# Hybrid layer: state-space branch, windowed attention, gated feed-forward, gated embedding

A Trainium2 kernel in Tile, and a series of changes to it. Each change is traced through the code, then its result is given.

The kernel runs 256 tokens of width 2048 through one layer, forming each product with its large weight matrices from three matmuls on high and low parts. The middle of the layer is a list of 176 `steps`, each multiplying two 128-row weight tiles into a PSUM pair from `acc_pair`. In step `i`, `run` loads weights for step `i + 8`, copies the high part for `i + 3`, issues the step's matmuls, wakes sleeping generators, and then subtracts the low part for `i + 3`. State-space, rotary and attention work lives in those generators, whose `yield` counts say at which step they go on. The written order under `tc.manual_schedule()` and the slots of small tagged pools (three for `yp`, two for `mid`, six for `w`) decide what waits for what.

## The inputs

The reference program's inputs, by name, type and shape:

~~~text
x: float32 [1, 256, 2048]
p: float32 [1, 1, 256, 256]
positions: int32 [1, 256]
attn_norm_g: float32 [1, 2048]
w_in: float32 [1, 2048, 8224]
conv_w: float32 [1, 4, 3072]
conv_b: float32 [1, 3072]
dt_bias: float32 [1, 32]
a_log: float32 [1, 32]
d_skip: float32 [1, 32]
ssm_norm_g: float32 [1, 2048]
q_norm_g: float32 [1, 64]
k_norm_g: float32 [1, 64]
sinks: float32 [1, 32]
w_out: float32 [1, 4096, 2048]
ffn_norm_g: float32 [1, 2048]
w_up: float32 [1, 2048, 11264]
ffn_conv_w: float32 [1, 3, 11264]
ffn_conv_b: float32 [1, 11264]
w_down: float32 [1, 5632, 2048]
ple_norm_g: float32 [1, 2048]
w_ple_gate: float32 [1, 2048, 2048]
w_ple_proj: float32 [1, 256, 2048]
ple_post_g: float32 [1, 2048]
~~~

## The kernel

This version passes the check below.

~~~python
import math
from contextlib import ExitStack
from fractions import Fraction
import numpy as np
import concourse.bass as bass
import concourse.tile as tile
from concourse import mybir
from concourse._compat import with_exitstack
F32 = mybir.dt.float32
F32R = mybir.dt.float32r
I32 = mybir.dt.int32
U16 = mybir.dt.uint16
AF = mybir.ActivationFunctionType
ALU = mybir.AluOpType
AX = mybir.AxisListType
PSUM = bass.MemoryType.PSUM
P = 128
T = 256
NB = T // P
D = 2048
KT = D // P
EPS = 1e-6
NC = 512
KG = 4
KW = 2
WB = 4
WR = 6
LINE = 512
HD = 64
ROPE = 16
HALF = ROPE // 2
THETA = 500000.0
NEG = -3.0e38
DFF = 5632
NPAIR = DFF // NC
SEGS = [2, 2, 2, 2, 2, 1]
PI = Fraction("3.14159265358979323846264338327950288419716939937510582097494459230781640628620899")
ROUND = 12582912.0
def _parts(value, *bits):
    out = []
    for n in bits:
        head = Fraction(round(value * 2**n), 2**n)
        out.append(float(head))
        value -= head
    return out + [float(np.float32(float(value)))]
def _turns(value):
    t = value / (2 * PI)
    return _parts(t - round(t), 13, 26)
@with_exitstack
def hybrid_layer(
    ctx: ExitStack,
    tc: tile.TileContext,
    x,
    xT,
    pT,
    pos,
    gains,
    ssm_cw,
    ffn_cw,
    rows,
    ppg,
    w_in,
    w_dt,
    w_out,
    w_up,
    w_down,
    w_pg,
    w_pe,
    out,
):
    nc = tc.nc
    V, S, G, PE = nc.vector, nc.scalar, nc.gpsimd, nc.tensor
    lead = ctx.enter_context(tc.tile_pool(name="lead", bufs=1)).tile([P, 480], F32, tag="lead", name="lead")
    wp = ctx.enter_context(tc.tile_pool(name="wp", bufs=WB))
    act = ctx.enter_context(tc.tile_pool(name="act", bufs=1))
    const = ctx.enter_context(tc.tile_pool(name="const", bufs=1))
    small = ctx.enter_context(tc.tile_pool(name="small", bufs=2))
    ps_acc = ctx.enter_context(tc.tile_pool(name="ps_acc", bufs=2, space=PSUM))
    ps_tr = ctx.enter_context(tc.tile_pool(name="ps_tr", bufs=2, space=PSUM))
    ms_ = ExitStack()
    ps_ms = ms_.enter_context(tc.tile_pool(name="ps_ms", bufs=2, space=PSUM))
    uid = [0]
    def nm(s):
        uid[0] += 1
        return f"{s}_{uid[0]}"
    sizes = {}
    def sb(pool, shape, tag, dt=F32, bufs=None):
        kw = {} if bufs is None else {"bufs": bufs}
        size = math.prod(shape[1:]) * (2 if dt in (mybir.dt.bfloat16, U16) else 4)
        tags = sizes.setdefault(pool.id, {})
        tags[tag] = max(tags.get(tag, 0), -(-size // 32) * 32 * (bufs or pool.bufs))
        return pool.tile(shape, dt, tag=tag, name=nm(tag), **kw)
    def fill(pool):
        n = -sum(sizes[pool.id].values()) % LINE
        if n:
            G.memset(sb(pool, [P, n // 4], "fill", bufs=1), 0.0)
    def acc_pair():
        return [ps_acc.tile([P, NC], F32, tag=f"acc{b}", name=nm(f"acc{b}")) for b in range(NB)]
    def tr_tile():
        return ps_tr.tile([P, NC], F32, tag="tr", name=nm("tr"))
    def ms_tile():
        return ps_ms.tile([P, NC], F32, tag="ms", name=nm("ms"))
    hp = ctx.enter_context(tc.tile_pool(name="hp", bufs=1))
    hres = [sb(hp, [P, D], f"h{b}") for b in range(NB)]
    mix = ExitStack()
    yp_ = mix.enter_context(tc.tile_pool(name="yp", bufs=3))
    xin_ = ExitStack()
    xin = xin_.enter_context(tc.tile_pool(name="xin", bufs=1))
    gn = sb(const, [P, 4 * KT], "gains")
    nc.scalar.dma_start(gn, gains)
    def load_first(k, pieces=1):
        xt = sb(xin, [P, T], "xt", bufs=6)
        nc.sync.dma_start(xt, xT[:, k, :])
        w = sb(wp, [P, KW, NC], "w", bufs=WR)
        n = KW // pieces
        for c in range(0, KW, n):
            cs = slice(c, c + n)
            nc.sync.dma_start(w[:, cs, :], w_in[cs, k // KW, :, (k % KW) * NC : (k % KW + 1) * NC].rearrange("c p n -> p c n"))
        return w, xt
    first = [load_first(0, KW), load_first(1, KW)]
    ps = ms_tile()
    one = nc.const_aps.tensor(1.0, [P, NC], mybir.dt.bfloat16)
    for _ in range(8):
        PE.matmul(ps, lhsT=one[:, :P], rhs=one, start=True, stop=True)
    ident = sb(const, [P, P], "ident")
    V.memset(ident, 1.0)
    G.affine_select(out=ident, in_=ident, compare_op=ALU.is_equal, fill=0.0, base=0, pattern=[[-1, P]], channel_multiplier=1)
    triu = sb(const, [P, P], "triu")
    sel = sb(const, [64, 32], "sel")
    V.tensor_tensor(out=sel, in0=ident[:64, :32], in1=ident[:64, 32:64], op=ALU.add)
    V.memset(triu, 1.0)
    G.affine_select(out=triu, in_=triu, compare_op=ALU.is_ge, fill=0.0, base=0, pattern=[[1, P]], channel_multiplier=-1)
    band = sb(const, [P, 2 * P], "band")
    V.memset(band, 0.0)
    G.affine_select(out=band[:, :P], in_=band[:, :P], compare_op=ALU.is_gt, fill=NEG, base=0, pattern=[[1, P]], channel_multiplier=-1)
    G.affine_select(out=band[:, P:], in_=band[:, P:], compare_op=ALU.is_ge, fill=NEG, base=0, pattern=[[-1, P]], channel_multiplier=1)
    nhalf = sb(const, [P, 16], "nhalf")
    V.memset(nhalf, -0.5)
    G.memset(lead, 0.0)
    junk = sb(const, [P, 1], "junk")
    S.copy(junk, nhalf[:, :1])
    scw = sb(const, [P, 24 * 5], "scw")
    rw = sb(const, [P, 256], "rows")
    dtb, alog, dsk, sink = (rw[:, i * 32 : (i + 1) * 32] for i in range(4))
    qg, kg_ = rw[:, 128:192], rw[:, 192:256]
    g_attn, g_ffn, g_ple, g_ssm = (gn[:, i * KT : (i + 1) * KT] for i in range(4))
    posi = sb(const, [P, NB], "posi", I32)
    def rstd(ss, n, cols, tag):
        t = sb(small, [P, cols], "rs_t")
        V.tensor_scalar(t, ss, 1.0 / n, EPS, op0=ALU.mult, op1=ALU.add)
        r = sb(small, [P, cols], tag)
        G.tensor_tensor(out=r, in0=t, in1=nhalf[:, :cols], op=ALU.pow)
        return r
    def split(src, hi, lo, scale=None):
        if scale is None:
            S.copy(hi, src)
            V.tensor_tensor(out=lo, in0=src, in1=hi.bitcast(F32), op=ALU.subtract)
        else:
            S.activation(out=hi, in_=src, func=AF.Copy, scale=scale)
            V.scalar_tensor_tensor(out=lo, in0=src, scalar=scale, in1=hi.bitcast(F32), op0=ALU.mult, op1=ALU.subtract)
    def load_w(src, kt=KW, pieces=1):
        w = sb(wp, [P, KW, NC], "w", bufs=WR)
        wh = sb(wp, [P, KW, NC], "wh", F32R)
        wl = sb(wp, [P, KW, NC], "wl", F32R)
        n = kt * NC // pieces
        w2, wh2, wl2 = (t.rearrange("p a b -> p (a b)") for t in (w, wh, wl))
        for i in range(pieces):
            s = slice(i * n, (i + 1) * n)
            nc.sync.dma_start(w2[:, s], src[:, s])
            split(w2[:, s], wh2[:, s], wl2[:, s])
        return wh, wl
    def products(acc, lhs, w, k0, kt, total, apart=False):
        wh, wl = w
        order = [(i, b) for i in range(kt) for b in range(NB)]
        if apart:
            order.sort(key=lambda ib: ib[1])
        for i, b in order:
            k = k0 + i
            hi, lo = lhs(k, b)
            PE.matmul(acc[b], lhsT=hi, rhs=wh[:, i, :], start=(k == 0), stop=False)
            PE.matmul(acc[b], lhsT=hi, rhs=wl[:, i, :], start=False, stop=False)
            PE.matmul(acc[b], lhsT=lo, rhs=wh[:, i, :], start=False, stop=(k == total - 1))
    def gemm(acc, lhs, srcs):
        for s, src in enumerate(srcs):
            products(acc, lhs, load_w(src), s * KW, KW, len(srcs) * KW, s == len(srcs) - 1)
    class Lhs:
        def __init__(self, pool, kt, tag):
            self.t = [
                (sb(pool, [P, KG, T], f"{tag}h{g}", F32R), sb(pool, [P, KG, T], f"{tag}l{g}", F32R))
                for g in range((kt + KG - 1) // KG)
            ]
        def part(self, k):
            h, l = self.t[k // KG]
            return h[:, k % KG, :], l[:, k % KG, :]
        def __call__(self, k, b):
            h, l = self.part(k)
            return h[:, b * P : (b + 1) * P], l[:, b * P : (b + 1) * P]
    def transpose_split(src, lhs, k0, gain=None):
        for half in range(2):
            tr = tr_tile().rearrange("p (a t) -> p a t", a=2)
            for i in range(2):
                f = half * 2 + i
                for b in range(NB):
                    PE.transpose(tr[:, i, b * P : (b + 1) * P], src[b][:, f * P : (f + 1) * P], ident)
            k = k0 + half * 2
            if gain is None:
                h, l = lhs.t[k // KG]
                j = k % KG
                split(tr, h[:, j : j + 2, :], l[:, j : j + 2, :])
            else:
                for i in range(2):
                    h, l = lhs.part(k + i)
                    split(tr[:, i, :], h, l, gain[:, k + i : k + i + 1])
    def conv_tile(ps, dst, taps, bias):
        n = len(taps)
        S.activation(out=dst, in_=ps, func=AF.Identity, scale=taps[n - 1], bias=bias)
        for s in range(1, n):
            V.scalar_tensor_tensor(
                out=dst[:, s:], in0=ps[:, : T - s], scalar=taps[n - 1 - s], in1=dst[:, s:], op0=ALU.mult, op1=ALU.add
            )
    def halves(t):
        return t.bitcast(U16).rearrange("p (n a) -> p a n", a=2)
    def turn(pool, half):
        n = half.shape[1] * half.shape[2]
        flip = sb(pool, [P, 2 * NC * NB // P, P], "flip", U16)
        nc.sync.dma_start_transpose(flip[:, : n // P, :], half.rearrange("p a n -> p (a n)"))
        return flip[:, : n // P, :].rearrange("p (a c) t -> p a c t", a=2)
    def together(dst, flip):
        G.tensor_copy(dst.bitcast(U16).rearrange("p c (t a) -> p c t a", a=2), flip.rearrange("p a c t -> p c t a"))
    def half_tile(pool, n=NB * NC):
        return sb(pool, [P, 2, NB * NC], "half", U16).rearrange("p a n -> p (a n)")[:, : 2 * n].rearrange("p (a n) -> p a n", a=2)
    def to_channels(pool, t):
        half = half_tile(pool)
        G.tensor_copy(half, halves(t))
        flip = turn(pool, half)
        yield 5
        for b in range(NB):
            together(v3(t, 4)[:, :, b * P : (b + 1) * P], flip[:, :, b * 4 : (b + 1) * 4])
    def convolve(src, dst, cw, ntap, c0):
        for f in range(4):
            w = cw[:, (c0 + f) * (ntap + 1) : (c0 + f + 1) * (ntap + 1)]
            conv_tile(src[:, f, :], dst[:, f, :], [w[:, j : j + 1] for j in range(ntap)], w[:, ntap : ntap + 1])
            if f % 2:
                yield 1
    def bc(a, n):
        return a.unsqueeze(2).to_broadcast([P, a.shape[1], n])
    def v3(a, m):
        return a.rearrange("p (a b) -> p a b", a=m)
    aT = Lhs(act, KT, "a")
    ssx = sb(small, [P, NB], "ssx", bufs=1)
    rx = sb(const, [P, NB], "rx")
    dtT = sb(small, [64, T], "hsq")
    acc_b, acc_c = acc_pair(), acc_pair()
    with xin_:
        wd = sb(xin, [P, KT, 32], "wd")
        dhl = sb(xin, [P, KT, 64], "dhl", F32R)
        for k in range(KT):
            w, xt = first[k] if k < len(first) else load_first(k)
            hi, lo = aT.part(k)
            if k == 0:
                V.tensor_scalar_mul(hi, xt, g_attn[:, :1])
                V.scalar_tensor_tensor(out=lo, in0=xt, scalar=g_attn[:, :1], in1=hi.bitcast(F32), op0=ALU.mult, op1=ALU.subtract)
            else:
                split(xt, hi, lo, g_attn[:, k : k + 1])
            wh = sb(wp, [P, KW, NC], "wh", F32R)
            wl = sb(wp, [P, KW, NC], "wl", F32R)
            for c in range(0, KW, 1 if k == 0 else KW):
                cs = slice(c, c + 1 if k == 0 else KW)
                split(w[:, cs, :], wh[:, cs, :], wl[:, cs, :])
            for c, acc in enumerate((acc_b, acc_c)):
                for b in range(NB):
                    h, l = aT(k, b)
                    PE.matmul(acc[b], lhsT=h, rhs=wh[:, c, :], start=(k == 0), stop=False)
                    PE.matmul(acc[b], lhsT=h, rhs=wl[:, c, :], start=False, stop=False)
                    PE.matmul(acc[b], lhsT=l, rhs=wh[:, c, :], start=False, stop=(k == KT - 1))
            if k == 3:
                nc.sync.dma_start(wd, w_dt)
                nc.sync.dma_start(scw, ssm_cw)
                nc.sync.dma_start(rw, rows.partition_broadcast(P))
                nc.sync.dma_start(posi, pos)
                split(wd, dhl[:, :, :32], dhl[:, :, 32:])
            if k in (5, 9):
                b = k // 4 - 1
                nc.sync.dma_start(hres[b], x[b])
                xs = sb(xin, [P, D], "xs")
                S.activation(out=xs, in_=hres[b], func=AF.Square, accum_out=ssx[:, b : b + 1])
        rx_ = rstd(ssx, D, NB, "rx_")
        V.tensor_copy(rx, rx_)
        ps = ms_tile()
        for k in range(KT):
            hi, lo = aT.part(k)
            if k:
                PE.matmul(ps[:32, :T], lhsT=dhl[:, k, :32], rhs=lo, start=False, stop=False)
            PE.matmul(ps[:64, :T], lhsT=dhl[:, k, :], rhs=hi, start=(k == 0), stop=(k == KT - 1))
            if not k:
                PE.matmul(ps[:32, :T], lhsT=dhl[:, k, :32], rhs=lo, start=False, stop=False)
        S.copy(dtT, ps[:64, :T])
    def scaled(acc, t):
        for b in range(NB):
            S.activation(out=t[:, b * NC : (b + 1) * NC], in_=acc[b], func=AF.Copy, scale=rx[:, b : b + 1])
    def add_to_h(acc, n):
        for b in range(NB):
            hs = hres[b][:, n * NC : (n + 1) * NC]
            V.tensor_tensor(out=hs, in0=hs, in1=acc[b], op=ALU.add)
    def next_lhs(lhs, ss, n, gain):
        for b in range(NB):
            sq = sb(small, [P, NC], "hsq")
            S.activation(out=sq, in_=hres[b][:, n * NC : (n + 1) * NC], func=AF.Square, accum_out=ss[:, b, n : n + 1])
        transpose_split([hres[b][:, n * NC : (n + 1) * NC] for b in range(NB)], lhs, 4 * n, gain)
    def finish_rstd(ss, tag):
        s1 = sb(small, [P, NB], "s1")
        V.tensor_reduce(out=s1, in_=ss, axis=AX.X, op=ALU.add)
        return rstd(s1, D, NB, tag)
    def project(lhs, w, i0, ni, after=None):
        for n in range(4):
            acc = acc_pair()
            gemm(acc, lhs, [w[i, n] for i in range(i0 * KG // KW, (i0 + ni) * KG // KW)])
            add_to_h(acc, n)
            if after:
                after(n)
    held = {}
    sleepers = {}
    now = [0]
    def spawn(chain, delay=1):
        sleepers.setdefault(now[0] + delay, []).append(chain)
    def wake():
        for chain in sleepers.pop(now[0], []):
            n = next(chain, 0)
            if n:
                spawn(chain, n)
    def chunk(c, then):
        n = KT // KW
        acc = []
        def step(s):
            def products_of(w):
                if s == 0:
                    acc.extend(acc_pair())
                products(acc, aT, w, s * KW, KW, KT, s == n - 1)
                if s == n - 1:
                    then(acc)
            return products_of
        return [(w_in[c, s], step(s)) for s in range(n)]
    def output(*groups):
        total = KG * len(groups)
        n_s = 2 * len(groups)
        ys_ = []
        def adding(acc, n):
            add_to_h(acc, n)
            yield 0
        def step(n, s, acc):
            def products_of(w):
                if not ys_:
                    ys_.extend(held.pop(i) for i in groups)
                if s == 0:
                    acc.extend(acc_pair())
                products(acc, lambda k, b: ys_[s // 2](k % KG, b), w, s * KW, KW, total, s == n_s - 1)
                if s == n_s - 1:
                    spawn(adding(acc, n))
            return products_of
        steps = []
        for n in range(4):
            acc = []
            steps += [(w_out[groups[s // 2] * 2 + s % 2, n], step(n, s, acc)) for s in range(n_s)]
        return steps
    loaded, ready = {}, {}
    def ahead(steps):
        for k in range(len(loaded), min(now[0] + WR + WB - 1, len(steps))):
            loaded[k] = sb(wp, [P, KW, NC], "w", bufs=WR)
            nc.sync.dma_start(loaded[k].rearrange("p a b -> p (a b)"), steps[k][0])
        lows = []
        for k in range(len(ready), min(now[0] + WB, len(steps))):
            ready[k] = sb(wp, [P, KW, NC], "wh", F32R), sb(wp, [P, KW, NC], "wl", F32R)
            S.copy(ready[k][0], loaded[k])
            lows.append(k)
        return lows
    def low(lows):
        for k in lows:
            V.tensor_tensor(out=ready[k][1], in0=loaded[k], in1=ready[k][0].bitcast(F32), op=ALU.subtract)
    def run(steps, until):
        while now[0] < until:
            lows = ahead(steps)
            steps[now[0]][1](ready[now[0]])
            wake()
            low(lows)
            now[0] += 1
    order = ctx.enter_context(ExitStack())
    order.enter_context(tc.manual_schedule())
    mid = mix.enter_context(tc.tile_pool(name="mid", bufs=2))
    ssd_ = ExitStack()
    sp = ssd_.enter_context(tc.tile_pool(name="ssd", bufs=1))
    dp = ssd_.enter_context(tc.tile_pool(name="dram", bufs=1, space=bass.MemoryType.DRAM))
    BT = sb(sp, [P, 4, T], "BT")
    CT = sb(sp, [P, 4, T], "CT")
    raw_b, raw_c = sb(sp, [P, NB * NC], "xa"), sb(sp, [P, 4, T], "xc").rearrange("p f t -> p (f t)")
    def b_or_c(t, dst, c0):
        yield from to_channels(mid, t)
        yield 1
        yield from convolve(v3(t, 4), dst, scw, 4, c0)
        S.activation(out=dst, in_=dst, func=AF.Silu)
    dt = sb(sp, [P, 64], "dt")
    dt4 = dt.rearrange("p (g c h) -> p g c h", g=4, c=NB)
    adt = sb(sp, [P, 64], "adt")
    adt4 = adt.rearrange("p (g c h) -> p g c h", g=4, c=NB)
    acs = sb(sp, [P, 64], "acs")
    eacs = sb(sp, [P, 64], "eacs")
    nacs = sb(sp, [P, 64], "nacs")
    scr = dp.tile([64, P], F32, tag="scr", name="scr")
    def steps_dt():
        tr = tr_tile()
        for b in range(NB):
            PE.matmul(tr[:, b * 32 : (b + 1) * 32], lhsT=dtT[:, b * P : (b + 1) * P], rhs=sel, start=True, stop=True)
        yield 1
        u = sb(sp, [P, 4, NB, 8], "dt_u")
        for b in range(NB):
            V.scalar_tensor_tensor(
                out=u[:, :, b, :], in0=v3(tr[:, b * 32 : (b + 1) * 32], 4), scalar=rx[:, b : b + 1], in1=v3(dtb, 4), op0=ALU.mult, op1=ALU.add
            )
        u = u.rearrange("p g c h -> p (g c h)")
        e = sb(sp, [P, 64], "dt_e")
        e1 = sb(sp, [P, 64], "dt_e1")
        l1 = sb(sp, [P, 64], "dt_l1")
        ea = sb(sp, [P, 32], "ea")
        V.scalar_tensor_tensor(out=e, in0=u, scalar=-1.0, in1=u, op0=ALU.mult, op1=ALU.min)
        S.activation(out=ea, in_=alog, func=AF.Exp)
        S.activation(out=e, in_=e, func=AF.Exp)
        yield 1
        V.tensor_scalar_add(e1, e, 1.0)
        S.activation(out=l1, in_=e1, func=AF.Ln)
        V.scalar_tensor_tensor(out=e, in0=e1, scalar=-1.0, in1=e, op0=ALU.add, op1=ALU.subtract)
        V.reciprocal(e1, e1)
        V.tensor_tensor(out=e, in0=e, in1=e1, op=ALU.mult)
        yield 1
        V.scalar_tensor_tensor(out=dt, in0=u, scalar=0.0, in1=l1, op0=ALU.max, op1=ALU.add)
        V.tensor_tensor(out=dt, in0=dt, in1=e, op=ALU.subtract)
        for b in range(NB):
            V.scalar_tensor_tensor(
                out=adt4[:, :, b, :], in0=dt4[:, :, b, :], scalar=-1.0, in1=v3(ea, 4), op0=ALU.mult, op1=ALU.mult
            )
        yield 2
        ps, ps2 = ms_tile(), ms_tile()
        PE.matmul(ps[:, :64], lhsT=triu, rhs=adt, start=True, stop=True)
        PE.matmul(ps2[:64, :P], lhsT=adt, rhs=triu, start=True, stop=True)
        yield 1
        acsT = sb(sp, [64, P], "acsT")
        V.tensor_copy(acsT, ps2[:64, :P])
        nc.sync.dma_start(scr, acsT)
        V.tensor_copy(acs, ps[:, :64])
        V.tensor_scalar_mul(nacs, acs, -1.0)
        S.activation(out=eacs, in_=acs, func=AF.Exp)
    segs, zts = {}, {}
    def decays(g):
        heads_ = [slice(g * 16 + c * 8, g * 16 + c * 8 + 8) for c in range(NB)]
        seg = [sb(sp, [P, 8, P], f"seg{c}") for c in range(NB)]
        for c in range(NB):
            nc.sync.dma_start(seg[c], scr[heads_[c], :].partition_broadcast(P))
        yield 2
        dec = sb(sp, [P, 8], "dec")
        V.tensor_tensor(out=dec, in0=seg[0][:, :, P - 1], in1=acs[:, heads_[0]], op=ALU.subtract)
        S.activation(out=dec, in_=dec, func=AF.Exp)
        for c in range(NB):
            G.affine_select(
                out=seg[c], in_=seg[c], compare_op=ALU.is_ge, fill=-1.0e30, base=0, pattern=[[0, 8], [1, P]], channel_multiplier=-1
            )
        yield 1
        for c in range(NB):
            for h in range(8):
                i = heads_[c].start + h
                S.activation(out=seg[c][:, h, :], in_=seg[c][:, h, :], func=AF.Exp, bias=nacs[:, i : i + 1])
                if c and h == 3:
                    yield 1
            if not c:
                yield 1
        yield 2
        cb, tr = tr_tile(), tr_tile()
        for c in range(NB):
            cs = slice(c * P, (c + 1) * P)
            PE.matmul(cb[:, cs], lhsT=BT[:, g, cs], rhs=CT[:, g, cs], start=True, stop=True)
        PE.transpose(tr[:, :P], BT[:, g, :P], ident)
        yield 1
        Bt = sb(sp, [P, P], "Bt")
        S.copy(Bt, tr[:, :P])
        for c in range(NB):
            V.tensor_tensor(
                out=seg[c], in0=seg[c], in1=cb[:, c * P : (c + 1) * P].unsqueeze(1).to_broadcast([P, 8, P]), op=ALU.mult
            )
            if not c:
                yield 1
        segs[g] = *seg, dec, Bt
    def ssd_z(g, acc):
        zts[g] = []
        for b in range(NB):
            z = sb(sp, [P, NC], f"z{b}")
            S.activation(out=z, in_=acc[b], func=AF.Silu, scale=rx[:, b : b + 1])
            zts[g].append(z)
        yield 0
    def ssd_x(g, acc):
        xa = sb(sp, [P, NB * NC], "xa")
        xb = [xa[:, b * NC : (b + 1) * NC] for b in range(NB)]
        scaled(acc, xa)
        yield from to_channels(mid, xa)
        yield 1
        xc = sb(sp, [P, 4, T], "xc")
        yield from convolve(v3(xa, 4), xc, scw, 4, 4 * g)
        S.activation(out=xc, in_=xc, func=AF.Silu)
        half = half_tile(mid)
        for b in range(NB):
            G.tensor_copy(
                half[:, :, b * NC : (b + 1) * NC].rearrange("p a (f t) -> p a f t", f=4),
                xc[:, :, b * P : (b + 1) * P].bitcast(U16).rearrange("p f (t a) -> p a f t", a=2),
            )
        flip = turn(mid, half)
        yield 5
        together(v3(xa, 8), flip)
        yield 1
        y = sb(mid, [P, NB * NC], "y")
        yb = [y[:, b * NC : (b + 1) * NC] for b in range(NB)]
        Xd = [sb(sp, [P, NC], f"Xd{b}") for b in range(NB)]
        skip = bc(dsk[:, g * 8 : (g + 1) * 8], HD)
        seg, dec, Bt = segs[g][:2], segs[g][2], segs[g][3]
        V.tensor_tensor(out=v3(Xd[0], 8), in0=v3(xb[0], 8), in1=bc(dt4[:, g, 0, :], HD), op=ALU.mult)
        xe = sb(sp, [P, NC], "xe")
        V.tensor_tensor(out=v3(xe, 8), in0=v3(Xd[0], 8), in1=bc(dec, HD), op=ALU.mult)
        yield 1
        V.tensor_tensor(out=v3(Xd[1], 8), in0=v3(xb[1], 8), in1=bc(dt4[:, g, 1, :], HD), op=ALU.mult)
        V.tensor_tensor(out=v3(yb[0], 8), in0=v3(xb[0], 8), in1=skip, op=ALU.mult)
        V.tensor_tensor(out=v3(yb[1], 8), in0=v3(xb[1], 8), in1=skip, op=ALU.mult)
        st = tr_tile()
        PE.matmul(st, lhsT=Bt, rhs=xe, start=True, stop=True)
        yield 1
        prev = sb(sp, [P, NC], "prev")
        S.copy(prev, st)
        yield 1
        off = tr_tile()
        yps = [ms_tile() for _ in range(NB)]
        for c in range(NB):
            for h in range(8):
                hs = slice(h * HD, (h + 1) * HD)
                PE.matmul(yps[c][:, hs], lhsT=seg[c][:, h, :], rhs=Xd[c][:, hs], start=True, stop=True)
        PE.matmul(off, lhsT=CT[:, g, P : 2 * P], rhs=prev, start=True, stop=True)
        yield 1
        V.tensor_tensor(out=yb[0], in0=yb[0], in1=yps[0], op=ALU.add)
        V.tensor_tensor(out=yb[1], in0=yb[1], in1=yps[1], op=ALU.add)
        yield 1
        t = sb(sp, [P, NC], "xe")
        V.tensor_tensor(out=v3(t, 8), in0=v3(off, 8), in1=bc(eacs[:, g * 16 + 8 : g * 16 + 16], HD), op=ALU.mult)
        V.tensor_tensor(out=yb[1], in0=yb[1], in1=t, op=ALU.add)
        yield 1
        ssy = sb(small, [P, NB], "ssy")
        for b in range(NB):
            V.tensor_tensor(out=yb[b], in0=yb[b], in1=zts[g][b], op=ALU.mult)
            S.activation(out=zts[g][b], in_=yb[b], func=AF.Square, accum_out=ssy[:, b : b + 1])
        yield 1
        ry = rstd(ssy, NC, NB, "ry")
        yield 1
        for b in range(NB):
            S.activation(out=yb[b], in_=yb[b], func=AF.Copy, scale=ry[:, b : b + 1])
        yield 1
        yield from to_channels(mid, y)
        yield 1
        yT = Lhs(yp_, KG, "y")
        for f in range(4):
            h, l = yT.part(f)
            split(v3(y, 4)[:, f, :], h, l, g_ssm[:, 4 * g + f : 4 * g + f + 1])
            if f == 1:
                yield 1
        held[g] = yT
    cos_t = sin_t = None
    def rotary():
            nonlocal cos_t, sin_t
            with tc.tile_pool(name="rope", bufs=1) as rp:
                posf = sb(rp, [P, NB], "posf")
                V.tensor_copy(posf, posi)
                ang = sb(rp, [P, NB, HALF], "ang")
                for j in range(HALF):
                    f = float(np.float32(THETA) ** np.float32(-2.0 * j / ROPE))
                    V.tensor_scalar_mul(ang[:, :, j], posf, f)
                n1, n2, kk, turn, mid, low = (sb(rp, [P, NB, HALF], t) for t in ("n1", "n2", "kk", "turn", "mid", "low"))
                def nearest(dst, src, scale):
                    V.tensor_scalar(dst, src, scale, ROUND, op0=ALU.mult, op1=ALU.add)
                    V.tensor_scalar_sub(dst, dst, ROUND)
                def add(dst, src, c):
                    V.scalar_tensor_tensor(out=dst, in0=src, scalar=c, in1=dst, op0=ALU.mult, op1=ALU.add)
                per_turn = 1.0 / (2.0 * math.pi)
                circle = _parts(2 * PI, 11, 24)
                rest = float(np.float32(circle[1] + circle[2]))
                f1, f2 = _turns(Fraction(2**13)), _turns(Fraction(2**24))
                nearest(n2, ang, 2.0**-24)
                add(ang, n2, -(2.0**24))
                nearest(n1, ang, 2.0**-13)
                yield 1
                add(ang, n1, -(2.0**13))
                nearest(kk, ang, per_turn)
                add(ang, kk, -circle[0])
                add(ang, kk, -circle[1])
                yield 1
                V.tensor_scalar_mul(low, kk, -circle[2])
                V.tensor_scalar_mul(turn, n1, f1[0])
                nearest(kk, turn, 1.0)
                V.tensor_tensor(out=turn, in0=turn, in1=kk, op=ALU.subtract)
                yield 1
                add(turn, n2, f2[0])
                nearest(kk, turn, 1.0)
                V.tensor_tensor(out=turn, in0=turn, in1=kk, op=ALU.subtract)
                V.tensor_scalar_mul(mid, n1, f1[1])
                yield 1
                add(mid, n2, f2[1])
                add(mid, n1, f1[2])
                add(mid, n2, f2[2])
                add(ang, turn, circle[0])
                yield 1
                add(low, turn, rest)
                add(low, mid, 2.0 * math.pi)
                nearest(kk, ang, per_turn)
                add(ang, kk, -circle[0])
                yield 1
                add(low, kk, -rest)
                V.tensor_tensor(out=ang, in0=ang, in1=low, op=ALU.add)
                nearest(kk, ang, per_turn)
                add(ang, kk, -circle[0])
                yield 1
                add(ang, kk, -rest)
                V.tensor_scalar(ang, ang, 3.1415925, -3.1415925, op0=ALU.min, op1=ALU.max)
                sin_t = sb(const, [P, NB, HALF], "sin")
                S.activation(out=sin_t, in_=ang, func=AF.Sin)
                V.scalar_tensor_tensor(out=kk, in0=ang, scalar=-1.0, in1=ang, op0=ALU.mult, op1=ALU.min)
                yield 1
                V.tensor_scalar_add(kk, kk, math.pi / 2)
                cos_t = sb(const, [P, NB, HALF], "cos")
                S.activation(out=cos_t, in_=kk, func=AF.Sin)
    steps = []
    for g in range(4):
        steps += chunk(2 + 2 * g, lambda acc, g=g: spawn(ssd_x(g, acc)))
        steps += chunk(3 + 2 * g, lambda acc, g=g: spawn(ssd_z(g, acc), 3))
        spawn(decays(g), 8 + 16 * g + 2)
    steps += output(0)
    ssd_steps = len(steps) + KT // KW
    first_q = []
    later = {}
    def q(j):
        return chunk(12 + j, (lambda acc: spawn(later["queries"](j, acc))) if j else first_q.extend)
    steps += q(0)
    steps += chunk(10, lambda acc: spawn(later["keys"](acc)))
    steps += chunk(11, lambda acc: spawn(later["load_v"](acc)))
    steps += q(1) + q(2) + output(1, 2) + q(3) + output(3, 4)
    for i in range(5, 8):
        steps += output(i)
    low(ahead(steps))
    scaled(acc_b, raw_b)
    scaled(acc_c, raw_c)
    spawn(steps_dt(), 0)
    spawn(b_or_c(raw_b, BT, 16), 0)
    spawn(b_or_c(raw_c, CT, 20), 4)
    spawn(rotary(), 34)
    run(steps, ssd_steps)
    ssd_.close()
    fill(const)
    ms_.close()
    hT = Lhs(act, KT, "a")
    ssh = sb(small, [P, NB, 4], "ssh", bufs=1)
    with tc.tile_pool(name="att_s", bufs=2) as as_, tc.tile_pool(name="att", bufs=2, reuse_waits="tile") as ap_, tc.tile_pool(name="ps_sc", bufs=1, space=PSUM) as ps_sc:
        qscaled = sb(as_, [P, HD], "qgs", bufs=1)
        V.tensor_scalar_mul(qscaled, qg, HD**-0.5)
        nsink = sb(as_, [P, 32], "nsink", bufs=1)
        V.tensor_scalar_mul(nsink, sink, -1.0)
        def turned(table, gain, tag):
            t = sb(as_, [P, NB, HALF], tag, bufs=1)
            V.tensor_tensor(out=t, in0=table, in1=gain.unsqueeze(1).to_broadcast([P, NB, HALF]), op=ALU.mult)
            return t
        qa, qc = qscaled[:, :HALF], qscaled[:, HALF:ROPE]
        qrope = [turned(t, g, f"qr{i}") for i, (t, g) in enumerate(((cos_t, qa), (sin_t, qc), (cos_t, qc), (sin_t, qa)))]
        krope = [cos_t, sin_t, cos_t, sin_t]
        kgain = sb(as_, [P, HD], "kgs", bufs=1)
        V.tensor_copy(kgain[:, :ROPE], kg_[:, :ROPE])
        V.tensor_tensor(out=kgain[:, ROPE:], in0=kg_[:, ROPE:], in1=qscaled[:, ROPE:], op=ALU.mult)
        def norm_rope(acc, rope, gain, put):
            r, ss, rs = [], [], []
            for b in range(NB):
                r.append(sb(ap_, [P, NC], "qkr"))
                S.activation(out=r[b], in_=acc[b], func=AF.Copy, scale=rx[:, b : b + 1])
                n = sb(small, [P, NC], "hsq")
                S.activation(out=n, in_=r[b], func=AF.Square)
                yield 1
                ss.append(sb(as_, [P, 8], "ss8"))
                V.tensor_reduce(out=ss[b], in_=v3(n, 8), axis=AX.X, op=ALU.add)
                rs.append(rstd(ss[b], HD, 8, "rs8"))
            yield 1
            for b in range(NB):
                r3 = v3(r[b], 8)
                V.tensor_tensor(out=r3, in0=r3, in1=bc(rs[b], HD), op=ALU.mult)
                if gain is not None:
                    G.tensor_tensor(out=r3, in0=r3, in1=gain.unsqueeze(1).to_broadcast([P, 8, HD]), op=ALU.mult)
                a, c_ = r3[:, :, :HALF], r3[:, :, HALF:ROPE]
                t = [sb(as_, [P, 8, HALF], f"rot{i}", bufs=1) for i in range(4)]
                for i, u_ in enumerate((a, c_, c_, a)):
                    G.tensor_tensor(out=t[i], in0=u_, in1=rope[i][:, b, :].unsqueeze(1).to_broadcast([P, 8, HALF]), op=ALU.mult)
                G.tensor_tensor(out=a, in0=t[0], in1=t[1], op=ALU.subtract)
                G.tensor_tensor(out=c_, in0=t[2], in1=t[3], op=ALU.add)
                put(b, r[b])
                yield 1
        qTs = {}
        def queries(j, acc):
            flips = []
            def put(b, n):
                half = half_tile(mid, NC)
                G.tensor_copy(half, halves(n))
                flips.append(turn(mid, half))
            yield from norm_rope(acc, qrope, None, put)
            yield 3
            qTs[j] = []
            for b in range(NB):
                qT = sb(ap_, [P, 4, P], f"qT{b}")
                together(qT, flips[b])
                qTs[j].append(qT)
                yield 1
        kT = sb(ap_, [P, 8, T], "kT", bufs=1)
        def keys(acc):
            flips = []
            def put(b, n):
                half = half_tile(mid)
                h5 = half.rearrange("p a (h e d) -> p a h e d", h=8, e=2)
                for e in range(2):
                    G.tensor_copy(h5[:, :, :, e, :], halves(n).rearrange("p a (h d) -> p a h d", h=8))
                flips.append(turn(mid, half))
            yield from norm_rope(acc, krope, kgain, put)
            yield 4
            for b in range(NB):
                together(kT[:, :, b * P : (b + 1) * P], flips[b])
                yield 1
        v = []
        def load_v(acc):
            for b in range(NB):
                t = sb(ap_, [P, NC], f"v{b}", bufs=1)
                S.activation(out=t, in_=acc[b], func=AF.Copy, scale=rx[:, b : b + 1])
                v.append(t)
            yield 0
        later.update(queries=queries, keys=keys, load_v=load_v)
        probs = {}
        def scores(j, b, kvs):
            W = (b + 1) * P
            m = 2 * len(kvs)
            qT = qTs[j][b]
            sc = ps_sc.tile([P, 2, 2 * NC // (2 * W), W], F32, tag="sc", name=nm("sc"))
            for kv in kvs:
                for i in range(2):
                    for e in range(2):
                        es = slice(e * HD, (e + 1) * HD)
                        PE.matmul(
                            sc[:, e, (kv - kvs[0]) * 2 + i, :], lhsT=qT[es, kv * 2 + i, :], rhs=kT[es, 2 * j + kv, :W], start=True, stop=True
                        )
            sc = sc.rearrange("p e m w -> p (e m) w")
            yield 1
            if b:
                s = sb(ap_, [P, 2 * m, W], "s1", bufs=3)
            else:
                s = v3(sb(mid, [P, NB * NC], "y"), 2 * m)
            V.tensor_tensor(out=s, in0=sc, in1=band[:, 2 * P - W :].unsqueeze(1).to_broadcast([P, 2 * m, W]), op=ALU.add)
            h0 = j * 8 + kvs[0] * 4
            def pairs(a):
                return a[:, h0 : h0 + 2 * m].rearrange("p (m e) -> p e m", e=2)
            nm_ = sb(as_, [P, 2 * m], "nm")
            V.tensor_reduce(out=nm_, in_=s, axis=AX.X, op=ALU.max, negate=True)
            yield 1
            V.tensor_tensor(out=v3(nm_, 2), in0=v3(nm_, 2), in1=pairs(nsink), op=ALU.min)
            es_ = sb(as_, [P, 2 * m], "es")
            V.tensor_tensor(out=v3(es_, 2), in0=v3(nm_, 2), in1=pairs(sink), op=ALU.add)
            den = sb(as_, [P, 2 * m], "den")
            S.activation(out=es_, in_=es_, func=AF.Exp)
            for h in range(2 * m):
                S.activation(out=s[:, h, :], in_=s[:, h, :], func=AF.Exp, bias=nm_[:, h : h + 1], accum_out=den[:, h : h + 1])
            yield 2
            V.tensor_tensor(out=den, in0=den, in1=es_, op=ALU.add)
            V.reciprocal(den, den)
            V.tensor_tensor(out=s, in0=s, in1=bc(den, W), op=ALU.mult)
            yield 1
            p = s.rearrange("p h w -> p (h w)")
            half = half_tile(mid)
            S.copy(half, halves(p))
            flip = turn(mid, half)
            yield 4
            together(p.rearrange("p (c t) -> p c t", t=P), flip)
            for kv in kvs:
                probs[j, b, kv] = [s[:, e * m + (kv - kvs[0]) * 2 :, :][:, :2].rearrange("p h (k t) -> p h k t", t=P) for e in range(2)]
        def values(j, wait):
            os_ = []
            for b in range(NB):
                o = tr_tile()
                os_.append(o)
                for kv in range(2):
                    pT = probs.pop((j, b, kv))
                    vs = slice((2 * j + kv) * HD, (2 * j + kv + 1) * HD)
                    for kb in range(b + 1):
                        for e in range(2):
                            PE.matmul(
                                v3(o[e * HD : (e + 1) * HD, kv * 2 * P : (kv + 1) * 2 * P], 2),
                                lhsT=v[kb][:, vs],
                                rhs=pT[e][:, :, kb, :],
                                start=(kb == 0),
                                stop=(kb == b),
                                skip_group_check=True,
                            )
            yield wait
            yT = Lhs(yp_, KG, "y")
            for b in range(NB):
                hi, lo = (t[:, :, b * P : (b + 1) * P] for t in yT.t[0])
                split(v3(os_[b], 4), hi, lo)
            held[4 + j] = yT
        base = ssd_steps - KT // KW - now[0]
        for j, first, value, wait in ((0, (32, 36, 39), 49, 8), (1, (44, 48, 52), 62, 1), (2, (56, 60, 65), 75, 6), (3, (74, 77, 80), 90, 1)):
            for n, (b, kvs) in zip(first, ((0, (0, 1)), (1, (0,)), (1, (1,)))):
                spawn(scores(j, b, kvs), base + n)
            spawn(values(j, wait), base + value)
        def next_hT(n):
            next_lhs(hT, ssh, n, g_ffn)
            yield 0
        for n in range(3):
            spawn(next_hT(n), base + 98 + 2 * n + 1)
        spawn(queries(0, first_q), 0)
        run(steps, len(steps))
        wake()
        assert not sleepers
        fill(as_)
        next_lhs(hT, ssh, 3, g_ffn)
    order.close()
    rh = finish_rstd(ssh, "rh")
    mix.close()
    pp = ctx.enter_context(tc.tile_pool(name="pe", bufs=1))
    pe = [sb(pp, [P, D], f"pe{b}") for b in range(NB)]
    fcw = sb(pp, [P, 88 * 4], "fcw")
    nc.scalar.dma_start(fcw, ffn_cw)
    fill(pp)
    ph = sb(pp, [P, 2, T], "ph", F32R)
    pl = sb(pp, [P, 2, T], "pl", F32R)
    ssp = sb(small, [P, NB, 4], "ssp", bufs=1)
    pt_ = v3(pe[0][:, : 2 * T], 2)
    nc.scalar.dma_start(pt_, pT)
    split(pt_, ph, pl)
    def embed():
        def plhs(k, b):
            return ph[:, k, b * P : (b + 1) * P], pl[:, k, b * P : (b + 1) * P]
        for n in range(4):
            acc = acc_pair()
            gemm(acc, plhs, [w_pe[n, g] for g in range(2 // KW)])
            for b in range(NB):
                pc = pe[b][:, n * NC : (n + 1) * NC]
                V.tensor_copy(pc, acc[b])
                sq = sb(small, [P, NC], "hsq")
                S.activation(out=sq, in_=pc, func=AF.Square, accum_out=ssp[:, b, n : n + 1])
    with tc.tile_pool(name="ffn", bufs=2) as fp:
        def up(c):
            acc = acc_pair()
            gemm(acc, hT, [w_up[c, g] for g in range(KT // KW)])
            uc = sb(fp, [P, 4, T], "uc", bufs=1)
            for b in range(NB):
                u_ = sb(fp, [P, NC], f"u{b}", bufs=1)
                S.activation(out=u_, in_=acc[b], func=AF.Copy, scale=rh[:, b : b + 1])
                half = sb(fp, [P, 2 * NC], f"half{b}", U16, 1)
                G.tensor_copy(half.rearrange("p (a n) -> p a n", a=2), u_.bitcast(U16).rearrange("p (n a) -> p a n", a=2))
                flip = sb(fp, [P, 8, P], f"flip{b}", U16, 1)
                nc.sync.dma_start_transpose(flip, half)
                G.tensor_copy(
                    uc[:, :, b * P : (b + 1) * P].bitcast(U16).rearrange("p f (t a) -> p f t a", a=2),
                    flip.rearrange("p (a f) t -> p f t a", a=2),
                )
            cv = sb(fp, [P, 4, T], f"cv{c // NPAIR}", bufs=2 - c // NPAIR)
            for f in range(4):
                w = fcw[:, (4 * c + f) * 4 : (4 * c + f + 1) * 4]
                conv_tile(uc[:, f, :], cv[:, f, :], [w[:, j : j + 1] for j in range(3)], w[:, 3:4])
            return cv
        pair = 0
        pending = []
        ssg = sb(small, [P, NB, 4], "ssg", bufs=1)
        for s, np_ in enumerate(SEGS):
            gT = Lhs(fp, KG * np_, "g")
            for i in range(np_):
                cg = up(pair + i)
                S.activation(out=cg, in_=cg, func=AF.Silu)
                cu = up(NPAIR + pair + i)
                G.tensor_tensor(out=cg, in0=cg, in1=cu, op=ALU.mult)
                split(cg, gT.t[i][0], gT.t[i][1])
            if pending:
                project(*pending.pop())
            pending.append((gT, w_down, pair, np_))
            pair += np_
        h2T = Lhs(act, KT, "a")
        project(*pending.pop(), lambda n: next_lhs(h2T, ssg, n, g_ple))
        embed()
    rg = finish_rstd(ssg, "rg")
    with tc.tile_pool(name="ple", bufs=2) as lp:
        pgt = sb(lp, [P, D], "ppg", bufs=1)
        nc.sync.dma_start(pgt, ppg.partition_broadcast(P))
        rp_ = finish_rstd(ssp, "rp")
        for b in range(NB):
            V.scalar_tensor_tensor(out=pe[b], in0=pe[b], scalar=rp_[:, b : b + 1], in1=pgt, op0=ALU.mult, op1=ALU.mult)
        for n in range(4):
            acc = acc_pair()
            gemm(acc, h2T, [w_pg[n, g] for g in range(KT // KW)])
            step = NC if n < 3 else NC // 2
            for b in range(NB):
                for c in range(0, NC, step):
                    ns = slice(n * NC + c, n * NC + c + step)
                    sg = sb(lp, [P, step], f"sg{step}", bufs=4)
                    S.activation(out=sg, in_=acc[b][:, c : c + step], func=AF.Sigmoid, scale=rg[:, b : b + 1])
                    V.tensor_tensor(out=sg, in0=sg, in1=pe[b][:, ns], op=ALU.mult)
                    V.tensor_tensor(out=sg, in0=sg, in1=hres[b][:, ns], op=ALU.add)
                    nc.sync.dma_start(out[b][:, ns], sg)
    fill(small)
def _cols(w, c0, n=NC):
    k = w.shape[0]
    return w[:, c0 : c0 + n].reshape(k // (KW * P), KW, P, n).transpose(0, 2, 1, 3).reshape(k // (KW * P), P, KW * n)
def _layout(a):
    o = {}
    x = a["x"].reshape(T, D)
    o["x"] = x.reshape(NB, P, D)
    o["xT"] = x.T.reshape(KT, P, T).transpose(1, 0, 2)
    o["pT"] = a["p"].reshape(T, 256).T.reshape(2, P, T).transpose(1, 0, 2)
    o["pos"] = a["positions"].reshape(NB, P).T
    def feat(v):
        return v.reshape(-1, P).T
    o["gains"] = np.concatenate([feat(a[k].reshape(-1)) for k in ("attn_norm_g", "ffn_norm_g", "ple_norm_g", "ssm_norm_g")], axis=1)
    def taps(w, b):
        wb = np.concatenate([w[0], b], axis=0)
        return wb.T.reshape(-1, P, wb.shape[0]).transpose(1, 0, 2).reshape(P, -1)
    o["ssm_cw"] = taps(a["conv_w"], a["conv_b"])
    o["ffn_cw"] = taps(a["ffn_conv_w"], a["ffn_conv_b"])
    o["rows"] = np.concatenate([a[k].reshape(-1) for k in ("dt_bias", "a_log", "d_skip", "sinks", "q_norm_g", "k_norm_g")])
    o["ppg"] = a["ple_post_g"].reshape(-1)
    w = a["w_in"][0]
    z0, x0, b0, c0, d0, q0 = 0, 2048, 4096, 4608, 5120, 5152
    k0, v0 = q0 + 2048, q0 + 2560
    order = [b0, c0]
    for g in range(4):
        order += [x0 + g * NC, z0 + g * NC]
    order += [k0, v0] + [q0 + g * NC for g in range(4)]
    o["w_in"] = np.stack([_cols(w, c) for c in order])
    o["w_dt"] = w[:, d0 : d0 + 32].reshape(KT, P, 32).transpose(1, 0, 2)
    w = a["w_out"][0]
    o["w_out"] = np.stack([_cols(w, n * NC) for n in range(4)], axis=1)
    w = a["w_up"][0]
    o["w_up"] = np.stack([_cols(w, c * NC) for c in range(2 * NPAIR)])
    w = a["w_down"][0]
    o["w_down"] = np.stack([_cols(w, n * NC) for n in range(4)], axis=1)
    w = a["w_ple_gate"][0]
    o["w_pg"] = np.stack([_cols(w, n * NC) for n in range(4)])
    w = a["w_ple_proj"][0]
    o["w_pe"] = np.stack([_cols(w, n * NC) for n in range(4)])
    return {k: np.ascontiguousarray(v) for k, v in o.items()}
def kernel(**inputs):
    import concourse.bacc as _bacc
    from concourse.bass_utils import run_bass_kernel_spmd as _run
    laid = _layout({k: np.asarray(v) for k, v in inputs.items()})
    nc = _bacc.Bacc("TRN2", target_bir_lowering=False, num_devices=1)
    arrays, args = {}, {}
    for name, a in laid.items():
        arrays[f"in_{name}_dram"] = a
        args[name] = nc.dram_tensor(f"in_{name}_dram", a.shape, mybir.dt.from_np(a.dtype), kind="ExternalInput").ap()
    args["out"] = nc.dram_tensor("out_0_dram", (NB, P, D), F32, kind="ExternalOutput").ap()
    with tile.TileContext(nc, schedule_with_timeline_sim=True) as tc:
        hybrid_layer(tc, **args)
    r = _run(nc, [arrays], core_ids=[0])
    return r.results[0]["out_0_dram"].reshape(1, T, D)
~~~

## The check

Each version is built for the chip and then run in the instruction-level simulator with its race detector on. The run must end, and the outputs must be finite and agree with the reference within bounds. A version can fail by a data race (a PSUM bank conflict among them), a semaphore race, a deadlock, NaN or inf, wrong values, a read of memory that it has not written, or a refusal by the build. The simulator fills memory that was never written with NaN and refuses most reads of bytes that still belong to an earlier tile. Tile gives a tile its slot at its first write; tiles of one tag take their slots in the order in which the code first writes them, while other ready work may be reordered; a deadlock over slots is found when the kernel is built.

## Change 1, to the kernel above

This one passes the check and is taken as given; a later change starts from it.

~~~diff
--- before.py
+++ after.py
@@ -363,25 +363,27 @@
             steps += [(w_out[groups[s // 2] * 2 + s % 2, n], step(n, s, acc)) for s in range(n_s)]
         return steps
     loaded, ready = {}, {}
-    def ahead(steps):
-        for k in range(len(loaded), min(now[0] + WR + WB - 1, len(steps))):
-            loaded[k] = sb(wp, [P, KW, NC], "w", bufs=WR)
-            nc.sync.dma_start(loaded[k].rearrange("p a b -> p (a b)"), steps[k][0])
-        lows = []
-        for k in range(len(ready), min(now[0] + WB, len(steps))):
-            ready[k] = sb(wp, [P, KW, NC], "wh", F32R), sb(wp, [P, KW, NC], "wl", F32R)
-            S.copy(ready[k][0], loaded[k])
-            lows.append(k)
-        return lows
-    def low(lows):
-        for k in lows:
-            V.tensor_tensor(out=ready[k][1], in0=loaded[k], in1=ready[k][0].bitcast(F32), op=ALU.subtract)
     def run(steps, until):
         while now[0] < until:
-            lows = ahead(steps)
-            steps[now[0]][1](ready[now[0]])
+            i = now[0]
+            for k in range(len(loaded), min(i + WR + WB - 1, len(steps))):
+                loaded[k] = sb(wp, [P, KW, NC], "w", bufs=WR)
+                nc.sync.dma_start(loaded[k].rearrange("p a b -> p (a b)"), steps[k][0])
+            lows = []
+            for k in range(len(ready), min(i + WB, len(steps))):
+                wh = sb(wp, [P, KW, NC], "wh", F32R)
+                wl = sb(wp, [P, KW, NC], "wl", F32R)
+                S.copy(wh, loaded[k])
+                ready[k] = wh, wl
+                lows.append(k)
+            if i == 0:
+                for k in lows:
+                    V.tensor_tensor(out=ready[k][1], in0=loaded[k], in1=ready[k][0].bitcast(F32), op=ALU.subtract)
+                lows = []
+            steps[i][1](ready[i])
             wake()
-            low(lows)
+            for k in lows:
+                V.tensor_tensor(out=ready[k][1], in0=loaded[k], in1=ready[k][0].bitcast(F32), op=ALU.subtract)
             now[0] += 1
     order = ctx.enter_context(ExitStack())
     order.enter_context(tc.manual_schedule())
@@ -392,6 +394,8 @@
     BT = sb(sp, [P, 4, T], "BT")
     CT = sb(sp, [P, 4, T], "CT")
     raw_b, raw_c = sb(sp, [P, NB * NC], "xa"), sb(sp, [P, 4, T], "xc").rearrange("p f t -> p (f t)")
+    scaled(acc_b, raw_b)
+    scaled(acc_c, raw_c)
     def b_or_c(t, dst, c0):
         yield from to_channels(mid, t)
         yield 1
@@ -644,9 +648,6 @@
     steps += q(1) + q(2) + output(1, 2) + q(3) + output(3, 4)
     for i in range(5, 8):
         steps += output(i)
-    low(ahead(steps))
-    scaled(acc_b, raw_b)
-    scaled(acc_c, raw_c)
     spawn(steps_dt(), 0)
     spawn(b_or_c(raw_b, BT, 16), 0)
     spawn(b_or_c(raw_c, CT, 20), 4)
@@ -805,7 +806,7 @@
                 split(v3(os_[b], 4), hi, lo)
             held[4 + j] = yT
         base = ssd_steps - KT // KW - now[0]
-        for j, first, value, wait in ((0, (32, 36, 39), 49, 8), (1, (44, 48, 52), 62, 1), (2, (56, 60, 65), 75, 6), (3, (74, 77, 80), 90, 1)):
+        for j, first, value, wait in ((0, (30, 34, 38), 48, 9), (1, (43, 47, 52), 62, 1), (2, (56, 60, 65), 75, 6), (3, (74, 77, 80), 90, 1)):
             for n, (b, kvs) in zip(first, ((0, (0, 1)), (1, (0,)), (1, (1,)))):
                 spawn(scores(j, b, kvs), base + n)
             spawn(values(j, wait), base + value)
~~~

## Change 2, to the kernel above

~~~diff
--- before.py
+++ after.py
@@ -392,6 +392,8 @@
     BT = sb(sp, [P, 4, T], "BT")
     CT = sb(sp, [P, 4, T], "CT")
     raw_b, raw_c = sb(sp, [P, NB * NC], "xa"), sb(sp, [P, 4, T], "xc").rearrange("p f t -> p (f t)")
+    scaled(acc_b, raw_b)
+    scaled(acc_c, raw_c)
     def b_or_c(t, dst, c0):
         yield from to_channels(mid, t)
         yield 1
@@ -798,7 +800,7 @@
                                 stop=(kb == b),
                                 skip_group_check=True,
                             )
-            yield wait
+            yield 1
             yT = Lhs(yp_, KG, "y")
             for b in range(NB):
                 hi, lo = (t[:, :, b * P : (b + 1) * P] for t in yT.t[0])
~~~

The change adds an earlier `scaled` call for `raw_b` and `raw_c`, keeping the later one, and replaces `yield wait` in `values` with `yield 1`. Two things are to be checked: whether writing `raw_b` and `raw_c` twice leaves the same values before `to_channels` reads them, and whether each `yT` in `values` can get one of the three `yp` slots without waiting on `output` steps ordered after its `split`.

`scaled` writes all 1024 columns of each tile from `acc_b` or `acc_c` and `rx`. Between the two pairs nothing calls `acc_pair`, because `chunk` does so only when a step runs. `to_channels` first runs inside `run`, after both pairs. The values are the same.

`values` for `j` 0 starts at step 72 + 49 = 121, and `yield 1` resumes it at 122. Groups 1, 2 and 3 hold the three `yp` slots. `output(1, 2)` is steps 112 to 127: group 1 is last read at 125, group 2 at 127, group 3 later still. So `S.copy(hi, src)` waits for step 125.

Step 125's `wl` is subtracted by `low(lows)` of step 122, after `wake()`. On VectorE it stands behind the split's `lo` subtract, and the Trainium skill, "PSUM — Partial Sum Buffer", calls that queue strict FIFO. `lo` reads `hi`, `hi` waits for step 125, step 125 waits for its `wl`, and that `wl` waits behind `lo`. The six `w` slots hold 125 to 130, so the load for 131 stops too. The circle is closed.

Verdict: it deadlocks.

Result: the version deadlocked.

~~~text
DeadlockException: Deadlock detected!
Tile yh0_826_3976 (needed by I-3978, InstTensorCopy from kernel.py::156) is waiting for a slot of tag 'yh0' of pool 'yp' (bufs=3); all of that tag's slots are held by yh0_396_2078, yh0_483_2518, yh0_594_2970.
Tile w_830_3992 (needed by I-3993, InstDMACopy from kernel.py::369) is waiting for a slot of tag 'w' of pool 'wp' (bufs=6); all of that tag's slots are held by w_793_3812, w_798_3835, w_803_3866, w_806_3884, w_813_3917, w_823_3959.
If the tiles on a line above must be live at the same time, raise bufs= for their tag or give some of them another tag.
  line 959, in kernel: with tile.TileContext(nc, schedule_with_timeline_sim=True) as tc:
~~~

## Change 3, to the kernel above

~~~diff
--- before.py
+++ after.py
@@ -392,6 +392,8 @@
     BT = sb(sp, [P, 4, T], "BT")
     CT = sb(sp, [P, 4, T], "CT")
     raw_b, raw_c = sb(sp, [P, NB * NC], "xa"), sb(sp, [P, 4, T], "xc").rearrange("p f t -> p (f t)")
+    scaled(acc_b, raw_b)
+    scaled(acc_c, raw_c)
     def b_or_c(t, dst, c0):
         yield from to_channels(mid, t)
         yield 1
@@ -805,7 +807,7 @@
                 split(v3(os_[b], 4), hi, lo)
             held[4 + j] = yT
         base = ssd_steps - KT // KW - now[0]
-        for j, first, value, wait in ((0, (32, 36, 39), 49, 8), (1, (44, 48, 52), 62, 1), (2, (56, 60, 65), 75, 6), (3, (74, 77, 80), 90, 1)):
+        for j, first, value, wait in ((0, (30, 34, 38), 48, 9), (1, (43, 47, 52), 62, 1), (2, (56, 60, 65), 75, 6), (3, (74, 77, 80), 90, 1)):
             for n, (b, kvs) in zip(first, ((0, (0, 1)), (1, (0,)), (1, (1,)))):
                 spawn(scores(j, b, kvs), base + n)
             spawn(values(j, wait), base + value)
~~~

The change adds an earlier `scaled` call for `raw_b` and `raw_c`, keeping the later one, and shifts the offsets of `scores` and `values` for `j` 0 and 1. Two things are to be checked: whether all four `probs` entries of `j` 0 are stored before `values` pops them, and whether the shifted chains' `half` and `flip` tiles, interleaved with those of `queries(1)`, get their two slots without a cycle.

`base` is 80 - 8 - 80, so offset `n` means step 72 + n. The three `j` 0 chains start at 102, 106 and 110, after `kT` is completed at 98. The yields in `scores` are 1, 1, 2, 1 and 4, so `probs` is stored at 111, 115 and 119. `values` pops at 72 + 48 = 120 and finds every entry.

`queries(1)` starts at 104, calls `put` at 107 and 108, and `together` at 112 and 113. The chains call `turn` at 107, 111, 115 and `together` at 111, 115, 119. At 107 a chain and a `put` take the two `flip` slots. The `put` at 108 gets the slot freed at 111, the chain at 111 the one freed at 112, the chain at 115 the one freed at 113. Each `half` is freed by its own transposing DMA. While the sync queue waits from 108, `w` is loaded through step 116, and the `wh` copies up to step 111 reach only 114. The `together` at 111 is reached, and no circle forms. The `j` 1 chains start at 115, 119 and 124, and `queries(2)` meets the last `j` 0 chain the same way: its `put` at 116 waits for the `together` at 119, with `w` loaded through 124. `values` for `j` 0 splits at 129, after step 125 has freed a `yp` slot. The doubled `scaled` rereads unchanged PSUM.

Verdict: it passes the check.

Result: the version passed the check.

## Change 4, on top of change 1

~~~diff
--- before.py
+++ after.py
@@ -806,7 +806,7 @@
                 split(v3(os_[b], 4), hi, lo)
             held[4 + j] = yT
         base = ssd_steps - KT // KW - now[0]
-        for j, first, value, wait in ((0, (30, 34, 38), 48, 9), (1, (43, 47, 52), 62, 1), (2, (56, 60, 65), 75, 6), (3, (74, 77, 80), 90, 1)):
+        for j, first, value, wait in ((0, (32, 36, 39), 49, 8), (1, (44, 48, 52), 62, 1), (2, (56, 60, 65), 75, 6), (3, (74, 77, 80), 90, 1)):
             for n, (b, kvs) in zip(first, ((0, (0, 1)), (1, (0,)), (1, (1,)))):
                 spawn(scores(j, b, kvs), base + n)
             spawn(values(j, wait), base + value)
~~~

The change puts the `scores` and `values` offsets for `j` 0 and 1 back to the kernel's original numbers, under the inlined `run`. Two things are to be checked: whether `values` for `j` 0 resumes its `split` only after the last `output(1, 2)` step frees a `yp` slot, and whether each `s1` tile's slot is free of `probs` still to be read when `scores` first writes it.

Offset `n` means step 72 + n, since `base` is 80 - 8 - 80. `values` for `j` 0 runs its matmuls at 121 and, with `wait` 8, splits at 129. Groups 1, 2 and 3 hold the three `yp` slots. `output(1, 2)` is steps 112 to 127, and group 1 is last read at 125. In the inlined `run`, the `wh` copy and the `wl` subtract for step 125 are both issued in step 122, so the matmuls of 125 need nothing behind the split. A slot is free for it.

The `s1` tag has three slots. A `b` 1 chain first writes its tile one step after it starts, which gives 109, 112, 121, 125, 133, 138, 150 and 153. `values` reads `probs` at 121, 134, 147 and 162. The fourth tile, at 125, takes the first's slot and the fifth, at 133, the second's, both read at 121. The sixth, at 138, and seventh, at 150, follow the reads at 134, and the eighth, at 153, follows the read at 147. No tile is taken while its `probs` are still to be read.

Verdict: it passes the check.

Result: the version passed the check.
